# A change to a kernel

A Trainium2 kernel in raw Bass. Each change is traced through the code before it is run; then its result is given, and at the end why.

## The inputs

From the reference program:

~~~python
D_MODEL = 1024
BATCH = 1
SEQ = 512
DEPTH = 2
GRID_W = 64
CTX_LEN = 256
HEAD_DIM = 64
GROUP_W = D_MODEL // 4
A_HEADS = GROUP_W // HEAD_DIM
A_KV = A_HEADS // 2
B_HEADS = GROUP_W // HEAD_DIM
B_KV = B_HEADS // 2
F_CH = 64
F_GROUPS = GROUP_W // F_CH
R_HEADS = GROUP_W // HEAD_DIM
MIX_W = 4 * GROUP_W
Q_BLOCK = 128
WINDOW = 128
RET_CHUNK = 128
ROPE_THETA = 10000.0
FF_DIM = -(-8 * D_MODEL // (3 * 256)) * 256
ALPHA = (2.0 * DEPTH) ** 0.25
BETA = (8.0 * DEPTH) ** -0.25
NORM_EPS = 1e-6
NEG_INF = -1e30
F32 = jnp.float32
SPLITS = (A_HEADS * HEAD_DIM, A_KV * HEAD_DIM, A_KV * HEAD_DIM,
          B_HEADS * HEAD_DIM, B_KV * HEAD_DIM, B_KV * HEAD_DIM,
          F_GROUPS * F_CH,
          GROUP_W, GROUP_W, GROUP_W, GROUP_W)
SPLIT_IDX = tuple(int(i) for i in np.cumsum(SPLITS)[:-1])
IN_W = sum(SPLITS)
kernel_name = 'hybrid_parallel_group_dit_block'
_drawn_inputs = setup_inputs
def setup_inputs(seed: int = 0) -> dict:
    key = jax.random.key(seed)
    ks = jax.random.split(key, 20)
    D = D_MODEL
    def nrm(k, shape, s):
        return jax.random.normal(k, shape, F32) * s
    gamma0 = 1.0 - 2.0 ** (-5.0 - jnp.arange(R_HEADS, dtype=F32))
    decay_logit = jnp.log(gamma0 / (1.0 - gamma0))
    return {
        'x': nrm(ks[0], (BATCH, SEQ, D), 1.0),
        'c': nrm(ks[1], (BATCH, D), 1.0),
        'ctx': nrm(ks[2], (BATCH, CTX_LEN, D), 1.0),
        'c_ctx': nrm(ks[3], (D,), 1.0),
        'w_mod': nrm(ks[4], (DEPTH, D, 6 * D), 0.5 * D ** -0.5),
        'b_mod': nrm(ks[5], (DEPTH, 6 * D), 0.02),
        'w_in': nrm(ks[6], (DEPTH, D, IN_W), D ** -0.5),
        'a_q_norm': 1.0 + nrm(ks[7], (DEPTH, HEAD_DIM), 0.02),
        'a_k_norm': 1.0 + nrm(ks[8], (DEPTH, HEAD_DIM), 0.02),
        'b_sink': nrm(ks[9], (DEPTH, B_HEADS), 0.5),
        'f_mix': nrm(ks[10], (DEPTH, F_GROUPS, F_CH, F_CH), F_CH ** -0.5),
        'r_decay': decay_logit[None, None, :] + nrm(ks[11], (DEPTH, 2, R_HEADS), 0.05),
        'r_gn_w': 1.0 + nrm(ks[12], (DEPTH, GROUP_W), 0.02),
        'w_out': nrm(ks[13], (DEPTH, MIX_W, D), BETA * MIX_W ** -0.5),
        'ln1_w': 1.0 + nrm(ks[14], (DEPTH, D), 0.02),
        'ln1_b': nrm(ks[15], (DEPTH, D), 0.02),
        'w_gate_up': nrm(ks[16], (DEPTH, D, 2 * FF_DIM), D ** -0.5),
        'w_down': nrm(ks[17], (DEPTH, FF_DIM, D), BETA * FF_DIM ** -0.5),
        'ln2_w': 1.0 + nrm(ks[18], (DEPTH, D), 0.02),
        'ln2_b': nrm(ks[19], (DEPTH, D), 0.02),
    }
def setup_inputs(seed=0):
    import zlib
    import numpy as np
    out = dict(_drawn_inputs(seed))
    spreads = {}
    factors = {'ctx': 3.921,
     'c_ctx': 2.954,
     'b_mod': 5.306,
     'a_q_norm': 33.922,
     'a_k_norm': 29.09,
     'b_sink': 25.64,
     'r_gn_w': 51.831}
    for name, (base, spread) in spreads.items():
        noise = np.random.default_rng([zlib.crc32(name.encode()), seed]).standard_normal(out[name].shape)
        drawn = base * np.exp(spread * noise) if base else spread * noise
        out[name] = __import__('jax').numpy.asarray(drawn.astype(out[name].dtype))
    for name, factor in factors.items():
        out[name] = (out[name] * factor).astype(out[name].dtype)
    return out
~~~

## The kernel

This version passes the check below. Parts that the changes do not touch are left out, as marked.

~~~python
from contextlib import ExitStack
import numpy as np
import concourse.bass as bass
from concourse import mybir
ALU = mybir.AluOpType
ACT = mybir.ActivationFunctionType
F32 = mybir.dt.float32
R32 = mybir.dt.float32r
AX = mybir.AxisListType.X
P = 128
D = 1024
DEPTH = 2
CTX, SEQ = 256, 512
TOK = CTX + SEQ
NT = TOK // P
CT = CTX // P
HD = 64
FF = 2816
FC = FF // P
HALF = FC // 2
KC = D // P
# ... lines 22 to 25 left out
RING = 8
LAT = list(range(CT, NT))
ALL = list(range(NT))
# ... lines 29 to 43 left out
    for key in order:
# ... lines 45 to 61 left out
    for half, items in FFN_MODS.items():
# ... lines 63 to 70 left out
FFN_WHEN = ffn_plan()
# ... lines 72 to 103 left out
def build(nc, x, c, ctx_in, c_ctx, w_mod, b_mod, w_in, a_q_norm, a_k_norm, b_sink, f_mix, r_decay,
# ... lines 105 to 107 left out
    with stack:
# ... lines 109 to 117 left out
        act_hi = place("act_hi", [P, KC, TOK], R32)
        HI_END = at[0]
        act_lo = place("act_lo", [P, KC, TOK], R32)
# ... lines 121 to 125 left out
        ring_hi = place("ring_hi", [P, RING, 512], R32)
        ring_lo = place("ring_lo", [P, RING, 512], R32)
        PR = at[0]
# ... lines 129 to 166 left out
        hbuf = place("hbuf", [P, 2, D], offset=PR + 48128)
# ... lines 168 to 185 left out
        mod_col = place("mod_col", [P, 4, KC, 2])
# ... lines 187 to 199 left out
        ps = stack.enter_context(nc.psum_tensor("ps", [P, 8, 512], F32))
        sems = {}
        def sem(*name):
            key = "_".join(str(n) for n in name)
            if key not in sems:
                sems[key] = stack.enter_context(nc.semaphore(key))
            return sems[key]
# ... lines 207 to 210 left out
        w_hi, w_ready, ring_used, mod_used = sem("w_hi"), sem("w_ready"), sem("ring_used"), sem("mod_used")
# ... lines 212 to 219 left out
        def tiles_of(l):
            return ALL if l < DEPTH - 1 else LAT
        def block_tiles(l, b):
            return tiles_of(l) if b == 2 else ALL
        def token_parts(l):
            return [(0, 384), (384, 384)] if l < DEPTH - 1 else [(CTX, SEQ)]
# ... lines 226 to 229 left out
        def unit_release_wait(e, u):
            _, n, slots, mods, _ = UNITS[u]
            if n:
                e.wait_ge(w_ready, slots)
# ... lines 234 to 239 left out
        def col_slots(item):
            l, seg, i = item
            b = MOD_BLOCKS[seg][i]
            which = b // 2 if seg == "modA" else b // 2 - 1
            return (mod_col[:, which, 4 * (b % 2):4 * (b % 2) + 4, 0:streams_of(item)],
                    b_col[:, 48 * l + 4 * b:48 * l + 4 * b + 4].unsqueeze(2).to_broadcast([P, 4, streams_of(item)]))
        GATE_NO = {(l, seg, i): 4 * l + 2 * s + i for l in range(DEPTH) for s, seg in enumerate(("modG", "modC")) for i in range(2)}
# ... lines 247 to 255 left out
        def acc_wait(e, l, seg, p, n, nt, last_slot):
            if n == nt - 1:
                e.wait_ge(ring_used, last_slot + 1)
            else:
                need(e, seg + "_acc", l, p * (nt - 1) + n + 1)
        def win_last_slot(l, b):
# ... lines 262 to 267 stand in the diff
                return hs_hi[:, s, :], hs_lo[:, s, :]
            s = ((p - 2) * HALF + j) % 8
            return act_hi[:, s, :], act_lo[:, s, :]
        def hid_slot_wait(e, l, p, j):
            n, depth = (p % 2) * HALF + j, 3 if p < 2 else 8
            if n >= depth:
                m = n - depth
                e.wait_ge(ring_used, dn_slot(l, p - p % 2 + m // HALF, m % HALF) + 1)
            elif p >= 2:
                e.wait_ge(ring_used, SLOT0[(l, "dn1")])
        def attn_pairs(l):
            pairs = []
            for g in "AB":
                for t in tiles_of(l):
                    if t < CT:
                        keys = [0, 1]
                    elif g == "A":
                        keys = ALL
                    else:
                        keys = [0, 1] + [k for k in (t - 1, t, t + 1) if CT <= k < NT]
# ... lines 288 to 291 left out
        def chunks_to(l, i, which=(0, 1, 2)):
            return sum(c in which for pair in attn_pairs(l)[:i] for c in range(chunks(pair)))
        def attn_columns(l):
            return {4 * n + 6: item for n, item in enumerate(FILL[:4])} if l == 0 else {}
        def ret_items(l):
            items = []
            for c in range(2):
                items += [(c, s, True) for s in ALL]
                if l < DEPTH - 1:
                    items += [(c, s, False) for s in range(CT)]
# ... lines 302 to 308 left out
        def ffn_acc(half, n):
            items = FFN_MODS[half]
            return n % 3 if half == (0, 1) else 0 if items[n][1] != "modC" else 1 + items[n][2]
        def ffn_sum_chunk(half, n):
            last = max(f for f in range(HALF) for _, m, _, part in FFN_WHEN[half][f] if m == n and part == 3)
            return last + 3
        def ffn_units_to(half, n):
            return max(u for f in range(HALF) for u, m, _, _ in FFN_WHEN[half][f] if m == n) + 1
        def norm_cols(key):
            return (key[0], "modB") if key[1] == 1 else (key[0] + 1, "modA")
# ... lines 319 to 333 stand in the diff
            nt, blocks = len(tiles_of(l)), [len(block_tiles(l, b)) for b in range(4)]
            n_attn, n_ret, need_ctx = len(attn_pairs(l)), len(ret_items(l)), l < DEPTH - 1
            return {
                "win_acc": sum(blocks) - 4, "gate_silu": 2 * len(token_parts(l)), "wout_acc": 2 * (nt - 1), "dn_acc": 4 * (nt - 1),
                "pre_ready": sum(blocks), "post_ready": sum(blocks), "qk_T": sum(blocks),
                "qk_read": sum(blocks), "ssq_ready": NT, "rms_sd": NT, "qkw_in": 32 if l == 0 else 48, "qkw_set": 1,
# ... lines 340 to 343 left out
                "g_done": 1, "g_ready": 1, "ab_done": nt, "ab_ready": nt, "four_done": 4 if need_ctx else 2,
# ... lines 345 to 347 left out
                "gn_var": 2, "gn_sd_ready": 2, "y_ready": 2, "y_hi": 2, "y_lo": 2, "norm_in": 64, "silu_ready": 2 * HALF, "hid_ready": 2 * HALF,
                "hid_hi": 4 * HALF, "hid_split": 4 * HALF, "wout_read": 2 * nt, "dn_read": 4 * nt,
            }[name]
        def need(e, name, l, n):
            before = NORMS[:NORMS.index(l)] if isinstance(l, tuple) else range(l)
            e.wait_ge(sem(name), n + sum(signals(name, k) for k in before))
        block = stack.enter_context(nc.Block())
        @block.sync
        def _(sp):
# ... lines 357 to 377 left out
            for l, seg in ORDER:
# ... lines 379 to 395 left out
                elif seg[:3] == "win":
                    first = int(seg == "win2")
# ... lines 398 to 422 left out
            for n, t in enumerate(LAT):
                sp.wait_ge(sem("x_ready"), n + 1)
                sp.dma_start(out[0, (t - CT) * P:(t - CT + 1) * P, :], X[:, t, :]).then_inc(sem("out_sent"), 16)
            sp.wait_ge(sem("out_sent"), 16 * len(LAT))
        @block.gpsimd
        def _(pool):
            def split(g, par, j, n_hi):
                nc.gpsimd.tensor_scalar(ring_hi[:, g % RING, :], stage[:, par, j * 512:(j + 1) * 512], 1.0, 0.0,
                                        ALU.mult, ALU.add).then_inc(w_hi, 1)
                pool.wait_ge(w_hi, n_hi)
                nc.gpsimd.tensor_tensor(ring_lo[:, g % RING, :], stage[:, par, j * 512:(j + 1) * 512],
                                        ring_hi[:, g % RING, :].bitcast(F32), ALU.subtract).then_inc(w_ready, 1)
            def attention(l):
                pairs = attn_pairs(l)
                for i, (g, t, b, _) in enumerate(pairs):
                    ch, c = 2 * "AB".index(g) + b, slice(t * P, (t + 1) * P)
# ... lines 439 to 464 stand in the diff
                        if g0 >= RING:
# ... lines 466 to 473 stand in the diff
            def product(o, a_hi, a_lo, b_hi, b_lo, first, last):
                nc.tensor.matmul(o, a_hi, b_hi, start=first, stop=False)
                nc.tensor.matmul(o, a_hi, b_lo, start=False, stop=False)
                return nc.tensor.matmul(o, a_lo, b_hi, start=False, stop=last)
# ... lines 478 to 543 left out
            def transposes(key, n):
                need(pe, "xn_ready", key, n + 1)
                if n > 0:
                    need(pe, "h_ready", key, n)
                    if shared_modulation(key, n - 1):
                        nt = len(tiles_of(key[0]))
                        need(pe, "h_half", key, signals("h_half", key) - (nt - n))
                for k in range(KC):
                    mm = nc.tensor.transpose(ps[:, 6 + k // 4, (k % 4) * P:(k % 4 + 1) * P], xn[:, n % 2, k * P:(k + 1) * P],
                                             ident[:, :])
                mm.then_inc(sem("xn_T"), 1)
            def project(l):
                g = SLOT0[(l, "win")]
                key = (l - 1, 2)
                tp = [0]
                def tpose(b, n, t):
                    nc_ = {0: 3, 1: 3, 2: 4, 3: 2}[b]
                    need(pe, "post_ready", l, pre_count(l, b, n))
                    if tp[0] >= 2:
                        need(pe, "qk_read", l, tp[0] - 1)
                    for k in range(nc_):
                        src = post[:, tp[0] % 2, k * P:(k + 1) * P]
# ... lines 566 to 581 stand in the diff
                                    need(pe, "pre_ready", l, pre_count(l, b - 1, pb.index(t)))
                                else:
                                    pb = block_tiles(l, b - 2)
                                    need(pe, "pre_ready", l, pre_count(l, b - 2, pb.index(t)))
                            s = slice(t * P, (t + 1) * P)
                            mm = product(ps[:, t, :], act_hi[:, j, s], act_lo[:, j, s],
                                         ring_hi[:, g % RING, :], ring_lo[:, g % RING, :], j == 0, j == KC - 1)
                            if n == len(tiles) - 1:
                                mm.then_inc(ring_used, 1)
                            elif j == KC - 1:
                                mm.then_inc(sem("win_acc"), 1)
# ... lines 593 to 604 left out
                for j in range(4):
                    pe.wait_ge(w_ready, g + 1)
# ... lines 607 to 614 left out
                    mm.then_inc(ring_used, 1)
# ... lines 616 to 618 left out
            def attention(l):
# ... lines 620 to 624 left out
                def scores(i):
# ... lines 626 to 640 left out
                    last = [None, None]
# ... lines 642 to 653 left out
                    last[0].then_inc(sem("scores_a_ready"), 1)
                    last[1].then_inc(sem("scores_b_ready"), 1)
# ... lines 656 to 762 left out
            def retention(l):
                items = ret_items(l)
                per = len(items) // 2
                half = [slice(0, HD), slice(HD, P)]
# ... lines 767 to 796 left out
            def mix_out(l):
                tiles = tiles_of(l)
                nt = len(tiles)
# ... lines 800 to 804 left out
                for j in range(8):
                    pe.wait_ge(w_ready, g + 1)
# ... lines 807 to 810 left out
                    for n, t in enumerate(tiles):
# ... lines 812 to 814 left out
                        if n == nt - 1:
                            mm.then_inc(ring_used, 1)
# ... lines 817 to 821 left out
                    elif j == 1:
                        spread(l, 1)
                    elif j == 4:
                        need(pe, "gn_sd_ready", l, 2)
                        mod_gates(l, "modG", 6)
                last_pass(l, key, tiles, "wout", 1, g, 8, lambda j, s: (act_hi[:, j, s], act_lo[:, j, s]), None)
            def last_pass(l, key, tiles, seg, p, g, m, left, ready):
                nt = len(tiles)
                for n, t in enumerate(tiles):
                    s = slice(t * P, (t + 1) * P)
                    if m == 8:
                        need(pe, seg + "_read", l, (p - 1) * nt + n + 1)
                    for j in range(8):
                        if n == 0:
                            pe.wait_ge(w_ready, g + j + 1)
                            if ready:
                                ready(j)
                        a_hi, a_lo = left(j, s)
                        mm = product(ps[:, t, :], a_hi, a_lo, ring_hi[:, (g + j) % RING, :],
                                     ring_lo[:, (g + j) % RING, :], j == 0 and m == 8, j == 7)
                        if n == nt - 1:
                            mm.then_inc(ring_used, 1)
                        elif j == 7:
# ... lines 845 to 853 stand in the diff
                g0 = SLOT0[(l, seg)]
                f0 = fh * HALF
                def chunk(g, f):
                    bank = 4 * (f % 2)
                    if f >= 2:
                        need(pe, "hid_ready", l, f0 + f - 1)
                    for n, item in enumerate(FFN_MODS[(l, fh)]):
                        if item in COL_NO and ffn_sum_chunk((l, fh), n) == f:
                            pe.wait_ge(ffn_mod_used, ffn_units_to((l, fh), n))
                            column_sums(item, mod_acc_ffn[:, ffn_acc((l, fh), n), :, :], bank + 3, 384 + 16 * (COL_NO[item] % 2))
                    for j in range(4):
                        pe.wait_ge(w_ready, g + j + 1)
                        for q in range(2):
                            k = 2 * j + q
                            for gu in range(2):
                                w = slice(q * 256 + gu * P, q * 256 + (gu + 1) * P)
                                wh, wl = ring_hi[:, (g + j) % RING, w], ring_lo[:, (g + j) % RING, w]
                                for r in range(parts):
                                    o = ps[:, bank + 2 * gu + r, 0:width]
# ... lines 873 to 884 stand in the diff
                    if item in COL_NO and ffn_sum_chunk((l, fh), n) >= HALF:
                        pe.wait_ge(ffn_mod_used, ffn_units_to((l, fh), n))
                        column_sums(item, mod_acc_ffn[:, ffn_acc((l, fh), n), :, :], 6 + COL_NO[item] % 2, 384)
                    elif item in GATE_NO:
                        pe.wait_ge(ffn_mod_used, ffn_units_to((l, fh), n))
                        gate_sums(item, mod_acc_ffn[:, ffn_acc((l, fh), n), :, :], 4 + item[2])
            def down(l, fh):
                tiles = tiles_of(l)
                nt = len(tiles)
                for dh in range(2):
                    p = 2 * fh + dh
                    n_outer = 3 if p == 3 else HALF
                    for j in range(n_outer):
# ... lines 898 to 900 left out
                        pe.wait_ge(w_ready, g + 1)
                        need(pe, "hid_split", l, p * HALF + j + 1)
                        a_hi, a_lo = hid_slot(p, j)
                        for n, t in enumerate(tiles):
                            if j == 0:
                                if dh == 0:
                                    need(pe, "hid_ready", l, (fh + 1) * HALF)
# ... lines 908 to 912 left out
                            if n == nt - 1:
                                mm.then_inc(ring_used, 1)
# ... lines 915 to 922 left out
            nc.tensor.transpose(ps[:, 2, 0:2 * KC], c_row[:, :], ident[0:2 * KC, 0:2 * KC]).then_inc(sem("c_T"), 1)
# ... lines 924 to 951 left out
        def _(act):
# ... lines 953 to 959 left out
            def mod_gates(l, seg, bank):
                for i, b in enumerate(MOD_BLOCKS[seg]):
# ... lines 962 to 965 left out
                                     ACT.Copy).then_inc(gate_read, 1)
            def norm_steps(key, tiles):
                last = key == (DEPTH - 1, 2)
                nt = len(tiles)
                which = 0 if key[1] != 1 else 1
                if not last:
                    act.wait_ge(col_read, cols_done(*norm_cols(key)))
                for step in range(nt + 5):
                    for s in (5, 3, 4, 2, 1) if step > nt else (5, 4, 3, 2, 1):
                        n = step - s + 1
                        if not 0 <= n < nt:
                            continue
                        t = tiles[n]
                        stream = 0 if t >= CT else 1
                        if s == 1:
                            need(act, "var1", key, n + 1)
                            a.activation(st[:, t, 14:15], st[:, t, 13:14], ACT.Sqrt, bias=eps[:, :]).then_inc(sem("sd1"), 1)
                        elif s == 2 and not last:
                            need(act, "var2", key, n + 1)
                            a.activation(st[:, t, 31:32], st[:, t, 30:31], ACT.Sqrt, bias=eps[:, :]).then_inc(sem("sd2"), 1)
                        elif s == 3 and not last:
                            need(act, "scale2", key, n + 1)
                            if n >= 2:
                                need(act, "xn_T", key, n - 1)
                            a.activation(xn[:, n % 2, :], X[:, t, :], ACT.Identity, bias=st[:, t, 33:34],
                                         scale=st[:, t, 32:33]).then_inc(sem("xn_ready"), 1)
                        elif s == 4 and not last:
                            need(act, "xn_T", key, n + 1)
                            if n >= 2:
                                wait_low(act, key, n - 2)
                            for k in range(4 if shared_modulation(key, n) else 0, KC):
                                ins = a.activation(hbuf[:, n % 2, k * P:(k + 1) * P], ps[:, 6 + k // 4, (k % 4) * P:(k % 4 + 1) * P],
                                                   ACT.Identity, bias=mod_col[:, 2 * which, k, stream:stream + 1],
                                                   scale=mod_col[:, 2 * which + 1, k, stream:stream + 1])
                            ins.then_inc(sem("h_ready"), 1)
                        elif s == 5 and not last:
# ... lines 1002 to 1004 left out
                            a.activation(act_hi[:, :, t * P:(t + 1) * P], hbuf[:, n % 2, :].rearrange("p (k t) -> p k t", k=KC),
                                         ACT.Copy).then_inc(sem("h_hi"), 1)
            def project(l):
# ... lines 1008 to 1024 left out
                for b in range(4):
# ... lines 1026 to 1033 left out
                    for n, t in enumerate(tiles):
                        if n == len(tiles) - 1:
                            act.wait_ge(ring_used, win_last_slot(l, b) + 1)
                        else:
                            need(act, "win_acc", l, sum(len(block_tiles(l, q)) - 1 for q in range(b)) + n + 1)
# ... lines 1039 to 1050 left out
                act.wait_ge(ring_used, win_last_slot(l, 4) + 1)
                for c in range(2):
                    for r, (c0, width) in enumerate(token_parts(l)):
                        a.activation(gate_ret[:, c, c0:c0 + width], ps[:, 2 * c + r, 0:width], ACT.Silu).then_inc(sem("gate_silu"), 1)
# ... lines 1055 to 1123 left out
            def fourier(l):
# ... lines 1125 to 1130 left out
                for n, t in enumerate(tiles):
                    need(act, "ab_done", l, n + 1)
                    a.activation(four_ab[:, t, :], ps[:, n % 4, :], ACT.Copy,
                                 scale=1.0 if t >= CT else (SEQ / CTX) ** 0.5).then_inc(sem("ab_ready"), 1)
# ... lines 1135 to 1149 left out
                for n in range(4 if need_ctx else 2):
                    ch = n % 2
                    if need_ctx and n < 2:
                        a.activation(act_hi[:, 4 + ch, 0:CTX], ps[:, 5, ch * 256:(ch + 1) * 256], ACT.Copy).then_inc(sem("four_hi"), 1)
                    else:
                        a.activation(act_hi[:, 4 + ch, CTX:TOK], ps[:, 6 + ch, :], ACT.Copy).then_inc(sem("four_hi"), 1)
            def group_norm(l, c):
                items = ret_items(l)
                parts = [(slice(CTX, TOK), 4 + 2 * c)] + ([(slice(0, CTX), 5 + 2 * c)] if l < DEPTH - 1 else [])
                live = slice(0 if l < DEPTH - 1 else CTX, TOK)
                need(act, "ret_values", l, len(items) // 2 * (c + 1))
                for cols, bank in parts:
# ... lines 1162 to 1166 left out
                for cols, bank in parts:
# ... lines 1168 to 1171 left out
                for cols, bank in parts:
# ... lines 1173 to 1175 left out
                a.activation(act_hi[:, 6 + c, live], gn_x[:, live], ACT.Copy).then_inc(sem("y_hi"), 1)
            def load_norm(l, w, b):
                act.dma_start(bc[:, 2, :], w[l].partition_broadcast(P)).then_inc(sem("norm_in"), 16)
                act.dma_start(bc[:, 3, :], b[l].partition_broadcast(P)).then_inc(sem("norm_in"), 16)
            def gate_half(l, fh):
# ... lines 1181 to 1192 stand in the diff
                    for n, (_, u, _, (ml, seg, i), part) in enumerate(units):
                        if (units[n - 2][0] if n >= 2 else -1) != done:
                            continue
                        if u >= 2:
                            act.wait_ge(ffn_mod_used, u - 1)
                        b = MOD_BLOCKS[seg][i]
                        src = w_mod[ml, part * 2 * P:(part * 2 + 2) * P, b * 512:(b + 1) * 512]
                        act.dma_start(mod_stage[:, u % 2, :, :], src.rearrange("(k p) c -> p k c", p=P)).then_inc(ffn_mod_in[u % 2], 16)
                if fh == 1:
# ... lines 1202 to 1208 stand in the diff
                need(act, "hid_ready", l, (fh + 1) * HALF)
                for p in (2 * fh, 2 * fh + 1):
                    for j in range(HALF):
                        if p == 0 and j == 3:
# ... lines 1213 to 1215 left out
            act.dma_start(c_row[0:KC, :], c[0].rearrange("(k p) -> k p", p=P)).then_inc(c_in, 16)
            act.dma_start(c_row[KC:2 * KC, :], c_ctx.rearrange("(k p) -> k p", p=P)).then_inc(c_in, 16)
            act.dma_start(b_rows[:, :], b_mod.rearrange("l (k p) -> (l k) p", p=P)).then_inc(sem("b_in"), 16)
            act.dma_start(ident[:, :], tab["ident"]).then_inc(ident_in, 16)
            for i in range(2):
                act.dma_start(X[:, CT + 2 * i:CT + 2 * i + 2, :],
                              x[0, 2 * i * P:(2 * i + 2) * P, :].rearrange("(t p) d -> p t d", p=P)).then_inc(x_in[i], 16)
            act.dma_start(X[:, 0:CT, :], ctx_in[0].rearrange("(t p) d -> p t d", p=P)).then_inc(x_in[2], 16)
# ... lines 1224 to 1230 left out
            a.activation(c_row[:, :], c_row[:, :], ACT.Silu).then_inc(sem("c_row_ready"), 1)
# ... lines 1232 to 1235 left out
            a.activation(c_silu[:, :, :], ps[:, 2, 0:2 * KC].rearrange("p (s k) -> p s k", s=2), ACT.Copy).then_inc(c_ready, 1)
# ... lines 1237 to 1245 left out
            def modulate(k):
                cols, s0 = slice(CTX, TOK), slice(0, CTX)
                a.activation(xnT[:, k, cols], xnT[:, k, cols], ACT.Identity, bias=mod_col[:, 0, k, 0:1], scale=mod_col[:, 1, k, 0:1])
                a.activation(xnT[:, k, s0], xnT[:, k, s0], ACT.Identity, bias=mod_col[:, 0, k, 1:2],
                             scale=mod_col[:, 1, k, 1:2]).then_inc(sem("start_h"), 1)
                act.wait_ge(sem("start_h"), k + 1)
                a.activation(act_hi[:, k, :], xnT[:, k, :], ACT.Copy).then_inc(sem("start_hi"), 1)
# ... lines 1253 to 1275 left out
            act.wait_ge(sem("start_raw_a"), NT)
            act.wait_ge(sem("start_raw_d"), NT)
# ... lines 1278 to 1285 left out
            for l in range(DEPTH):
                tiles = tiles_of(l)
                nt = len(tiles)
# ... lines 1289 to 1318 left out
        def _(dve):
# ... lines 1320 to 1326 left out
            def done(ins, name):
                raised[name] = raised.get(name, 0) + 1
                ins.then_inc(sem(name), 1)
                dve.wait_ge(sem(name), raised[name])
            def low(dst, src, high):
                return v.tensor_tensor(dst, src, high.bitcast(F32), ALU.subtract)
            def residual(l, seg, p, n, t, nt, last_slot, half, fresh):
                acc_wait(dve, l, seg, p, n, nt, last_slot)
# ... lines 1335 to 1337 left out
                cols = slice(half * 512, half * 512 + 512)
                link(v.tensor_tensor(y, y, bc[:, 0 if t >= CT else 1, cols], ALU.mult))
                if fresh:
                    ins = v.scalar_tensor_tensor(X[:, t, cols], X[:, t, cols], ALPHA, y, ALU.mult, ALU.add)
                else:
                    ins = v.tensor_tensor(X[:, t, cols], X[:, t, cols], y, ALU.add)
                done(ins, seg + "_read")
            def half_stats(t, o, h):
                return v.bn_stats(st[:, t, o + 6 * h:o + 6 * h + 6], X[:, t, h * 512:(h + 1) * 512])
            def variance(t, o, signal):
                done(v.bn_aggr(st[:, t, o + 12:o + 14], st[:, t, o:o + 12]), signal)
            def norm_steps(key, tiles, first):
                last = key == (DEPTH - 1, 2)
                which = 0 if key[1] != 1 else 1
# ... lines 1352 to 1367 stand in the diff
                                wait_low(dve, key, n - 2)
                            stream = 0 if t >= CT else 1
                            for k in range(4):
                                ins = v.tensor_scalar(hbuf[:, n % 2, k * P:(k + 1) * P], ps[:, 6, k * P:(k + 1) * P],
                                                      mod_col[:, 2 * which + 1, k, stream:stream + 1],
                                                      mod_col[:, 2 * which, k, stream:stream + 1], ALU.mult, ALU.add)
                            done(ins, "h_half")
                        if s == 0 and first:
                            first(n, t)
                            link(half_stats(t, 0, 1))
                            variance(t, 0, "var1")
                        elif s == 1:
                            if first:
                                need(dve, "sd1", key, n + 1)
# ... lines 1382 to 1384 left out
                                link(v.scalar_tensor_tensor(X[:, t, :], X[:, t, :], st[:, t, 12:13], bc[:, 2, :],
                                                            ALU.subtract, ALU.mult))
                                ins = v.scalar_tensor_tensor(X[:, t, :], X[:, t, :], st[:, t, 15:16], bc[:, 3, :],
                                                             ALU.mult, ALU.add)
                                if last:
                                    done(ins, "x_ready")
# ... lines 1391 to 1393 left out
                            link(half_stats(t, 17, 1))
                            variance(t, 17, "var2")
                        elif s == 2 and not last:
                            need(dve, "sd2", key, n + 1)
                            link(v.reciprocal(st[:, t, 32:33], st[:, t, 31:32]))
                            done(v.scalar_tensor_tensor(st[:, t, 33:34], st[:, t, 29:30], -1.0, st[:, t, 32:33],
                                                        ALU.mult, ALU.mult), "scale2")
            def project(l):
                tp = [0]
                def by_head(q):
                    return q[:, 0:256].rearrange("p (a b d) -> p a b d", a=2, b=2)
                def by_key_head(q):
                    return q[:, 0:256].rearrange("p (b a d) -> p a b d", a=2, b=2)
                def rotate(dst, src, heads, grid, t):
                    table = (rope_grid if grid else rope_seq)[:, t - CT, :, :]
# ... lines 1409 to 1411 left out
                    pat = "p (h a s d) -> p h a s d"
                    sw = dict(a=axes, s=2, d=part)
                    t5 = tmp2[:, 0:n].rearrange(pat, **sw)
                    s5 = src.rearrange(pat, **sw)
                    sin = table[:, 1, :].rearrange("p (a s d) -> p a s d", **sw)
                    for s in range(2):
                        ins = v.tensor_tensor(t5[:, :, :, s, :], s5[:, :, :, 1 - s, :],
                                              sin[:, :, s, :].unsqueeze(1).to_broadcast([P, heads, axes, part]), ALU.mult)
                    link(ins)
                    link(v.tensor_tensor(s3, s3, table[:, 0, :].unsqueeze(1).to_broadcast([P, heads, HD]), ALU.mult))
                    if heads == 6:
                        v.tensor_tensor(by_key_head(dst), by_head(src), by_head(tmp2), ALU.add)
                        return v.tensor_tensor(dst[:, 256:384], src[:, 256:384], tmp2[:, 256:384], ALU.add)
                    return v.tensor_tensor(dst, src, tmp2[:, 0:n], ALU.add)
                def arrange(b, n, t):
                    lat = t >= CT
# ... lines 1428 to 1431 left out
                    if b == 0:
# ... lines 1433 to 1440 left out
                        ins = v.tensor_tensor(dst[:, 256:384].rearrange("p (h d) -> p h d", d=HD),
# ... lines 1442 to 1483 left out
            def ffn_terms(half, f):
                for u, n, item, part in FFN_WHEN[half][f]:
                    acc = mod_acc_ffn[:, ffn_acc(half, n), :, :]
                    dve.wait_ge(ffn_mod_in[u % 2], 16 * (u // 2 + 1))
                    if part == 0:
                        for m in range(n):
                            if ffn_acc(half, m) == ffn_acc(half, n):
                                summed_wait(dve, FFN_MODS[half][m])
# ... lines 1492 to 1498 left out
            def attention(l):
# ... lines 1500 to 1520 left out
                def normalize(i):
# ... lines 1522 to 1524 left out
                    v.tensor_tensor(o_nrm[:, i % 2, :], o_raw[:, i % 2, 0:P], o_raw[:, i % 2, P:2 * P],
                                    ALU.mult).then_inc(sem("o_norm"), 1)
# ... lines 1527 to 1576 left out
            def retention(l):
# ... lines 1578 to 1580 left out
                def decays(i):
# ... lines 1582 to 1585 left out
                    for a in range(2):
# ... lines 1587 to 1589 left out
                        else:
                            k = s - CT if lat else s
                            d = strip[c][:, a, 384 - P * k:384 - P * k + n]
                        v.tensor_tensor(decayed[:, i % 2, a, 0:n], ps[:, 2 * (i % 2) + a, 0:n], d,
                                        ALU.mult).then_inc(sem("decayed_ready"), 1)
                def scaled(c):
                    need(dve, "gn_sd_ready", l, c + 1)
                    link(v.reciprocal(gn_sd[:, live], gn_sd[:, live]))
                    link(v.scalar_tensor_tensor(gn_sd[:, live], gate_ret[:, c, live], gn_w[:, c:c + 1], gn_sd[:, live],
                                                ALU.mult, ALU.mult))
                    done(v.tensor_tensor(gn_x[:, live], gn_x[:, live], gn_sd[:, live], ALU.mult), "y_ready")
                def scaled_low(c):
                    need(dve, "y_hi", l, c + 1)
                    done(low(act_lo[:, 6 + c, live], gn_x[:, live], act_hi[:, 6 + c, live]), "y_lo")
# ... lines 1604 to 1606 left out
                    if i == len(items) - 2:
                        scaled(0)
                scaled_low(0)
                scaled(1)
                scaled_low(1)
# ... lines 1612 to 1622 stand in the diff
                    for n, item in enumerate(FFN_MODS[(l, fh)]):
                        if item in COL_NO and ffn_sum_chunk((l, fh), n) == f:
# ... lines 1625 to 1631 stand in the diff
            def down_low(l, fh):
                tiles = tiles_of(l)
                nt = len(tiles)
                cols = slice(0 if l < DEPTH - 1 else CTX, TOK)
                def lows(p, js):
                    for j in js:
                        hi_, lo_ = hid_slot(p, j)
                        need(dve, "hid_hi", l, p * HALF + j + 1)
                        done(low(lo_[:, cols], hid[:, j, cols], hi_[:, cols]), "hid_split")
                p = 2 * fh
                lows(p, range(HALF))
                lows(p + 1, range(2))
                for n, t in enumerate(tiles):
                    residual(l, "dn", p, n, t, nt, dn_slot(l, p, HALF - 1), 0, fh == 0)
                    if fh == 1:
                        link(half_stats(t, 0, 0))
                lows(p + 1, range(2, HALF))
                if fh == 0:
                    for n, t in enumerate(tiles):
                        residual(l, "dn", p + 1, n, t, nt, dn_slot(l, p + 1, HALF - 1), 1, True)
# ... lines 1652 to 1693 left out
            for l in range(DEPTH):
                tiles = tiles_of(l)
                nt = len(tiles)
# ... lines 1697 to 1702 left out
                last = SLOT0[(l, "wout")] + 7
# ... lines 1704 to 1742 left out
~~~

## The check

Each version is built for the chip and then run in the instruction-level simulator with its race detector on. The run must end, and the outputs must be finite and agree with the reference within bounds. A version can fail by a data race, a semaphore race, a deadlock, NaN or inf, wrong values, a read of memory that it has not written, or a refusal by the build. The simulator fills memory that was never written with NaN and refuses most reads of bytes that still belong to an earlier tile.

## Change 1, to the kernel above

~~~diff
--- before.py
+++ after.py
@@ -262,6 +262,15 @@
             return SLOT0[(l, "win")] + (8 * b + 7 if b < 4 else 35)
         def dn_slot(l, p, j):
             return SLOT0[(l, f"dn{p // 2}")] + (p % 2) * HALF + j
+        def gate_banks(l, fh, f):
+            parts, e = len(token_parts(l)), f % 2
+            if (fh, f) == (0, 1):
+                return slice(4, 3 + 2 * parts, 2), slice(5, 4 + 2 * parts, 2)
+            return slice(4 * e, 4 * e + parts), slice(4 * e + 2, 4 * e + 2 + parts)
+        def half_place(l, f, gu, r):
+            if l < DEPTH - 1:
+                return ps[:, 4 + gu + 2 * r if f else 2 * gu + r, 0:384], slice(r * 384, (r + 1) * 384)
+            return ps[:, 4 + gu if f else 2 * gu, r * 256:(r + 1) * 256], slice(CTX + r * 256, CTX + (r + 1) * 256)
         def hid_slot(p, j):
             if p < 2:
                 s = (p * HALF + j) % 3
@@ -319,15 +328,14 @@
         def norm_tiles(key):
             return len(tiles_of(key[0]))
         def wait_low(e, key, n):
-            first = norm_tiles(key) - 2
-            need(e, "act_ready", key, n + 1) if n < first else need(e, "last_ready", key, n - first + 1)
+            need(e, "low_ready", key, n + 1)
         def shared_modulation(key, n):
             return n >= len(tiles_of(key[0])) - 2
         NORMS = [(l, w) for l in range(DEPTH) for w in (1, 2)]
         def signals(name, l):
             if isinstance(l, tuple):
-                if name in ("act_ready", "last_ready"):
-                    return 0 if l == (DEPTH - 1, 2) else 2 if name[0] == "l" else len(tiles_of(l[0])) - 2
+                if name == "low_ready":
+                    return 0 if l == (DEPTH - 1, 2) else len(tiles_of(l[0]))
                 if name == "h_half":
                     return 0 if l == (DEPTH - 1, 2) else 2
                 return len(tiles_of(l[0]))
@@ -439,26 +447,12 @@
                     need(pool, "o_hi", l, i + 1)
                     nc.gpsimd.tensor_tensor(act_lo[:, ch, c], o_nrm[:, i % 2, :], act_hi[:, ch, c].bitcast(F32),
                                             ALU.subtract).then_inc(sem("o_lo"), 1)
-            def norm_low(key, n, t):
-                c = slice(t * P, (t + 1) * P)
-                need(pool, "h_hi", key, n + 1)
-                nc.gpsimd.tensor_tensor(act_lo[:, :, c], hbuf[:, n % 2, :].rearrange("p (k t) -> p k t", k=KC),
-                                        act_hi[:, :, c].bitcast(F32), ALU.subtract).then_inc(sem("act_ready"), 1)
-            norm_before = {(l, "win"): (l - 1, 2) for l in range(1, DEPTH)}
-            norm_before.update({(l, "gu0"): (l, 1) for l in range(DEPTH)})
             for l, seg in ORDER:
                 u0, g0 = UNIT0[(l, seg)], SLOT0[(l, seg)]
                 if seg == "wout":
                     attention(l)
                 if seg in MOD_BLOCKS or seg == "modS":
                     continue
-                lows = []
-                if (l, seg) in norm_before:
-                    key = norm_before[(l, seg)]
-                    tiles = tiles_of(key[0])
-                    lows = [(key, n, t) for n, t in enumerate(tiles[:-2])]
-                    while len(lows) > 1:
-                        norm_low(*lows.pop(0))
                 for n in SEGMENTS[seg]:
                     unit_wait(pool, u0)
                     for j in range(n):
@@ -466,8 +460,6 @@
                             pool.wait_ge(ring_used, g0 - 7)
                         split(g0, u0 % 2, j, g0 + 1)
                         g0 += 1
-                        if lows and j % 2:
-                            norm_low(*lows.pop(0))
                     u0 += 1
         @block.tensor
         def _(pe):
@@ -566,16 +558,29 @@
                         mm = nc.tensor.transpose(ps[:, 6 + tp[0] % 2, k * P:(k + 1) * P], src, ident[:, :])
                     mm.then_inc(sem("qk_T"), 1)
                     tp[0] += 1
-                for b in range(4):
+                if l > 0:
+                    for n, t in enumerate(ALL):
+                        wait_low(pe, key, n)
+                        for j in range(8):
+                            pe.wait_ge(w_ready, g + j + 1)
+                            s = slice(t * P, (t + 1) * P)
+                            mm = product(ps[:, t, :], act_hi[:, j, s], act_lo[:, j, s],
+                                         ring_hi[:, (g + j) % RING, :], ring_lo[:, (g + j) % RING, :], j == 0, j == KC - 1)
+                            if n == NT - 1:
+                                mm.then_inc(ring_used, 1)
+                            elif j == KC - 1:
+                                mm.then_inc(sem("win_acc"), 1)
+                        if n + 2 < NT:
+                            transposes(key, n + 2)
+                    g += 8
+                for b in range(1 if l else 0, 4):
                     tiles = block_tiles(l, b)
                     for j in range(8):
                         pe.wait_ge(w_ready, g + 1)
                         for n, t in enumerate(tiles):
-                            if l == 0 and b == 0:
+                            if b == 0:
                                 if n == 0:
                                     pe.wait_ge(sem("start_lo"), j + 1)
-                            elif j == 0 and b == 0:
-                                wait_low(pe, key, n)
                             elif j == 0:
                                 pb = block_tiles(l, b - 1)
                                 if t in pb:
@@ -845,9 +850,6 @@
                             mm.then_inc(sem(seg + "_acc"), 1)
                     if n >= 4 and key != (DEPTH - 1, 2):
                         transposes(key, n - 4)
-                if key != (DEPTH - 1, 2):
-                    for n in range(max(nt - 4, 0), nt):
-                        transposes(key, n)
             def gate_up(l, fh):
                 lo_col, width, parts = (0, 384, 2) if l < DEPTH - 1 else (CTX, 512, 1)
                 seg = f"gu{fh}"
@@ -873,12 +875,35 @@
                                     s = slice(lo_col + r * width, lo_col + (r + 1) * width)
                                     mm = product(o, wh, wl, act_hi[:, k, s], act_lo[:, k, s], k == 0, k == 7)
                         mm.then_inc(ring_used, 1)
+                def half(f, r):
+                    for j in range(4):
+                        g = g0 + 4 * f + j
+                        pe.wait_ge(w_ready, g + 1)
+                        for q in range(2):
+                            k = 2 * j + q
+                            for gu in range(2):
+                                w = slice(q * 256 + gu * P, q * 256 + (gu + 1) * P)
+                                o, s = half_place(l, f, gu, r)
+                                mm = product(o, ring_hi[:, g % RING, w], ring_lo[:, g % RING, w], act_hi[:, k, s], act_lo[:, k, s],
+                                             k == 0, k == 7)
+                        if r:
+                            mm.then_inc(ring_used, 1)
                 if fh == 0:
-                    for n in (len(tiles_of(l)) - 3, len(tiles_of(l)) - 1):
-                        wait_low(pe, (l, 1), n)
+                    key, nt = (l, 1), len(tiles_of(l))
+                    for n in range(max(nt - 4, 0), nt // 2 + 1):
+                        transposes(key, n)
+                    for f in range(2):
+                        wait_low(pe, key, nt // 2 - 1)
+                        need(pe, "wout_read", l, 2 * nt if f else nt + nt // 2)
+                        half(f, 0)
+                        if nt // 2 + 1 + f < nt:
+                            transposes(key, nt // 2 + 1 + f)
+                    wait_low(pe, key, nt - 1)
+                    for f in range(2):
+                        half(f, 1)
                 else:
                     need(pe, "dn_read", l, 2 * len(tiles_of(l)))
-                for f in range(HALF):
+                for f in range(0 if fh else 2, HALF):
                     chunk(g0 + 4 * f, f)
                 need(pe, "hid_ready", l, f0 + HALF - 1)
                 for n, item in enumerate(FFN_MODS[(l, fh)]):
@@ -1181,12 +1206,13 @@
                 width, parts = (384, 2) if l < DEPTH - 1 else (512, 1)
                 lo_col = 0 if l < DEPTH - 1 else CTX
                 g0 = SLOT0[(l, f"gu{fh}")]
-                def chunk(e, done, free):
+                def chunk(f, done, free):
+                    e = f % 2
                     act.wait_ge(ring_used, done)
                     if free is not None:
                         need(act, "hid_ready", l, free)
                     ins = a.activation(silu_g[:, e, lo_col:TOK].rearrange("p (r n) -> p r n", r=parts),
-                                       ps[:, 4 * e:4 * e + parts, 0:width], ACT.Silu)
+                                       ps[:, gate_banks(l, fh, f)[0], 0:width], ACT.Silu)
                     ins.then_inc(sem("silu_ready"), 1)
                 units = [(f, *unit) for f in range(HALF) for unit in FFN_WHEN[(l, fh)][f]]
                 def load_mods(done):
@@ -1202,7 +1228,7 @@
                     act.wait_ge(ring_used, g0)
                 load_mods(-1)
                 for f in range(HALF):
-                    chunk(f % 2, g0 + 4 * f + 4, fh * HALF + f - 1 if f >= 2 else None)
+                    chunk(f, g0 + 4 * f + 4, fh * HALF + f - 1 if f >= 2 else None)
                     load_mods(f)
             def down_hi(l, fh):
                 cols = slice(0 if l < DEPTH - 1 else CTX, TOK)
@@ -1352,16 +1378,18 @@
                 if not last:
                     dve.wait_ge(col_read, cols_done(*norm_cols(key)))
                 for step in range(len(tiles) + 4):
-                    for s in (4, 2, 1, 0, 3):
+                    if not last:
+                        for n in (step - 4, step - 3):
+                            if 0 <= n < len(tiles) and n == step - (4 if shared_modulation(key, n) else 3):
+                                need(dve, "h_hi", key, n + 1)
+                                c = slice(tiles[n] * P, (tiles[n] + 1) * P)
+                                done(low(act_lo[:, :, c], hbuf[:, n % 2, :].rearrange("p (k t) -> p k t", k=KC), act_hi[:, :, c]),
+                                     "low_ready")
+                    for s in (2, 1, 0, 3):
                         n = step - s
                         if not 0 <= n < len(tiles):
                             continue
                         t = tiles[n]
-                        if s == 4 and not last and n >= len(tiles) - 2:
-                            need(dve, "h_hi", key, n + 1)
-                            c = slice(t * P, (t + 1) * P)
-                            done(low(act_lo[:, :, c], hbuf[:, n % 2, :].rearrange("p (k t) -> p k t", k=KC), act_hi[:, :, c]),
-                                 "last_ready")
                         if s == 3 and not last and shared_modulation(key, n):
                             need(dve, "xn_T", key, n + 1)
                             if n >= 2:
@@ -1612,11 +1640,11 @@
             def up_half(l, fh):
                 width, parts = (384, 2) if l < DEPTH - 1 else (512, 1)
                 lo_col = 0 if l < DEPTH - 1 else CTX
-                def chunk(e, j):
-                    pat = dict(r=parts)
+                def chunk(j):
+                    e, pat = j % 2, dict(r=parts)
                     done(v.tensor_tensor(hid[:, j, lo_col:TOK].rearrange("p (r n) -> p r n", **pat),
                                     silu_g[:, e, lo_col:TOK].rearrange("p (r n) -> p r n", **pat),
-                                    ps[:, 4 * e + 2:4 * e + 2 + parts, 0:width], ALU.mult), "hid_ready")
+                                    ps[:, gate_banks(l, fh, j)[1], 0:width], ALU.mult), "hid_ready")
                 late = []
                 for f in range(HALF):
                     need(dve, "silu_ready", l, fh * HALF + f + 1)
@@ -1625,7 +1653,7 @@
                             read_columns(item, 4 * (f % 2) + 3, 384 + 16 * (COL_NO[item] % 2))
                         elif item in COL_NO and f == HALF - 1 and ffn_sum_chunk((l, fh), n) >= HALF:
                             late.append(item)
-                    chunk(f % 2, f)
+                    chunk(f)
                     ffn_terms((l, fh), f)
                 for item in late:
                     read_columns(item, 6 + COL_NO[item] % 2, 384)
~~~

### Trace

1. The hunks in order.
 - `gate_banks`, `half_place`: new PSUM maps for the first two chunks of `gu0`.
 - `wait_low`, `signals`: `act_ready` and `last_ready` become one semaphore, `low_ready`, counting every tile of a norm.
 - gpsimd: `norm_low` and its interleaving in the weight split are removed.
 - PE `project`: for l > 0, block 0 runs tile by tile over eight ring slots, with `transposes(key, n + 2)` between tiles.
 - PE `last_pass`: its trailing transposes are removed.
 - PE `gate_up`: `half` is added, with transposes moved in; `chunk` starts at f = 2 for fh = 0.
 - ACT `gate_half` and DVE `up_half`: banks come from `gate_banks`.
 - DVE `norm_steps`: all the norm's `act_lo` subtractions now stand here, at the top of each step, with lag 4 for the last two tiles and lag 3 for the others.

2. PSUM maps. With parts = 2, `half_place` gives f = 0 banks 0 and 2 (r = 0), then 1 and 3. For f = 1 it gives 4 and 5, then 6 and 7. `gate_banks` for (0, 1) gives slices 4:7:2 = {4, 6} for gate and 5:8:2 = {5, 7} for up, which match. With parts = 1, f = 1 uses banks 4 and 5, columns r*256, again matching. In that case the r = 1 group starts in the same bank after the r = 0 group is complete. A new start clears bits and leaves data, as the Trainium skill's PSUM page states, so r = 0 keeps its values.

3. Do the transposes in banks 6 and 7 clash with half(1, 1)? That call follows `wait_low(pe, key, nt - 1)`. `low_ready` for the last tile follows its `h_hi`, whose activation reads the `hbuf` filled from those banks. The printed chain orders the reads first. Lines 1002 to 1004, the rest of the wait before `h_hi`, are left out.

4. Ring slots. `half` uses slots g0 to g0+7, eight in all, and raises `ring_used` only for r = 1, in slot order. The tile-outer block in `project` also holds exactly eight slots and raises `ring_used` on the last tile. RING is 8, so the splits for those eight slots do not need a slot of the same group freed.

5. Removal on gpsimd. The waits that go are the `h_hi` needs inside `norm_low`. Readers now use `low_ready`, raised by `done(low(act_lo[:, :, c], ...), "low_ready")`. Its totals are nt per norm and 0 for the last norm, matching `if not last`. DVE elementwise on SBUF operands is legal, and the same `low` form was already used there.

6. DVE schedule against ACT schedule, key (0, 1), nt = 6. DVE maps n = step - s: s = 2 raises `scale2`, s = 1 raises `var2`, s = 0 raises `var1`. ACT maps n = step - s + 1: s = 5 raises `h_hi`, s = 4 `h_ready`, s = 3 `xn_ready`, s = 2 `sd2`, s = 1 `sd1`. So `h_hi` for tile n is issued at ACT step n + 4.

7. DVE trips by hand.
 - Step 0: var1(0).
 - Step 1: var2(0), var1(1).
 - Step 2: scale2(0), var2(1), var1(2).
 - Step 3 begins with the new loop, n in (-1, 0). For n = 0, `shared_modulation` asks 0 >= 4, false, so the test is 0 == 3 - 3, true. DVE therefore executes `need(dve, "h_hi", key, 1)` before anything else in step 3.
 At this point `scale2` stands at 1, `var2` at 2 and `var1` at 3.

8. ACT trips.
 - Step 0: sd1(0).
 - Step 1: sd2(0), sd1(1).
 - Step 2: s = 3, n = 0 needs scale2 >= 1, which is met, and raises xn_ready(0); then s = 2, n = 1 needs var2 >= 2, met; s = 1, n = 2 needs var1 >= 3, met.
 - Step 3: s = 5 has n = -1 and is skipped; s = 4, n = 0 needs xn_T and raises h_ready; s = 3, n = 1 runs `need(act, "scale2", key, n + 1)` with value 2.
 The first `h_hi` is issued only at step 4.

9. Can scale2 reach 2 while DVE waits? scale2(1) is raised at DVE step 3, s = 2, which lies after the `h_hi` wait of step 7. ACT is an in-order queue and cannot skip from step 3 to step 4. ACT waits for scale2 = 2, and DVE waits for h_hi = 1. Even without that wait, ACT step 3 needs var2 = 3 and var1 = 4, both raised later in DVE step 3.

10. Can another path raise `h_hi` early? The printed raiser is the s = 5 branch only; the start of layer 0 uses `start_hi` instead. Reordering with (5, 3, 4, 2, 1) applies only for step > nt and does not alter step 3. Lines 1002 to 1004 precede the activation in that branch and cannot move it to an earlier step.

11. Why the earlier form did not lock. DVE took only shared tiles with n = step - 4, so at step S it waited for `h_hi` of tile S - 4, at the front of ACT step S, which needs DVE steps only up to S - 1. The other tiles were subtracted on gpsimd, whose `h_hi` wait held up no statistics. The lag of 3 at the head of a step breaks this by one step.

12. PE side of the same point. transposes(0) comes after tile index 4 of `last_pass`, whose `wout_read` waits concern the earlier pass, so xn_T reaches 1 and ACT does arrive at the blocked wait. With no xn_ready(1), PE then blocks in transposes(1) after tile index 5.

13. Weighing. The bank maps, ring slots and counts hold on the printed lines. The cycle between DVE step 3 and ACT step 3 depends on no timing and arises at the first norm after the output projection of layer 0. The forecast is a deadlock: `h_hi` and `scale2` are expected to wait on each other for ever.

Verdict before the run: it deadlocks (chance of passing: 3 in 100).

### Result

The version deadlocked.

~~~text
DeadlockException: Deadlock detected!
simulate(): machine quiescent with 26 timeline(s) still parked — deadlock:
  core 0 I-12291: parked on SemWait { wait: SyncWait { sync_type: semaphore, id: 213, ant_name: Some("scale2"), wait_mode: sem_ge_imm, wait_value: Some(2), wait_reg: None }, receive_overhead_ns: 8 }
  core 0 I-14448: parked on SemWait { wait: SyncWait { sync_type: semaphore, id: 214, ant_name: Some("h_hi"), wait_mode: sem_ge_imm, wait_value: Some(1), wait_reg: None }, receive_overhead_ns: 7 }
  core 0 I-222: parked on SemWait { wait: SyncWait { sync_type: semaphore, id: 111, ant_name: Some("w_ready"), wait_mode: sem_ge_imm, wait_value: Some(64), wait_reg: None }, receive_overhead_ns: 0 }
[cut]
~~~

## Trying a fix

Steps 7 to 9 found it: h_hi >= 1 is DVE's step 3 wait, and scale2 >= 2 is ACT's. The w_ready 64 wait looks secondary; the message is cut. The lag-3 choice set it off. Lag 4 for every tile places each subtraction after the preceding DVE step's statistics, still on DVE.

~~~diff
--- before.py
+++ after.py
@@ -1379,11 +1379,10 @@
                     dve.wait_ge(col_read, cols_done(*norm_cols(key)))
                 for step in range(len(tiles) + 4):
-                    if not last:
-                        for n in (step - 4, step - 3):
-                            if 0 <= n < len(tiles) and n == step - (4 if shared_modulation(key, n) else 3):
-                                need(dve, "h_hi", key, n + 1)
-                                c = slice(tiles[n] * P, (tiles[n] + 1) * P)
-                                done(low(act_lo[:, :, c], hbuf[:, n % 2, :].rearrange("p (k t) -> p k t", k=KC), act_hi[:, :, c]),
-                                     "low_ready")
+                    n = step - 4
+                    if not last and 0 <= n < len(tiles):
+                        need(dve, "h_hi", key, n + 1)
+                        c = slice(tiles[n] * P, (tiles[n] + 1) * P)
+                        done(low(act_lo[:, :, c], hbuf[:, n % 2, :].rearrange("p (k t) -> p k t", k=KC), act_hi[:, :, c]),
+                             "low_ready")
                     for s in (2, 1, 0, 3):
                         n = step - s
~~~

At DVE step S, h_hi of tile S - 4 heads ACT step S and needs statistics only through DVE step S - 1. ACT reuses hbuf at step S after low_ready of tile S - 5, also already raised. The loop still reaches the last tile, so totals stay nt. PE's moved transposes follow available tiles for six and four tiles. The remaining risk is a race or wrong value in the new PE order or left-out waits, previously hidden. Chance of passing: 80 in 100.

The patched version passed the check.

The run confirms that lag 4 for every tile clears the deadlock and hides no second fault in this check; the patched version was not run on a chip. The patch cures the fault and keeps the subtractions on DVE. It gives up the three-step lag of the unshared tiles. By the printed lines, the subtraction of unshared tile n could instead stand at the end of DVE step n + 3, after that step's statistics, and keep that lag; this was not run. The bank maps and the new PE order passed only together with the rest.

## Why change 1 failed

The rule is that a wait in an in-order queue may ask only for a signal whose producer needs nothing that stands behind the wait. The lag of 3 at the head of a DVE step breaks it, by `n = step - s` on DVE against `n = step - s + 1` on ACT. Before the change, gpsimd waited for the unshared tiles, and DVE waited only at lag 4. By the code and the Trainium skill's hang page, which names unsatisfiable semaphore waits as a cause, a chip would likely hang too (not run).

The trace in hindsight. The forecast was right, and steps 7 to 9 decided it. Step 10 looks for raisers of `h_hi` among the printed lines only; the deadlock shows that no hidden path helped. Step 11 named the lag, and the patched version, which alters only that, bears it out. Step 12, where PE blocks in `transposes(1)`, was not seen in the message. By step 12 the failing run stopped before `gate_up`, so it did not test the bank maps of steps 2 and 3; the patched version ran them, and the ring slots of step 4, and passed.

To carry over. When a change adds or moves a wait on another engine's result in a software-pipelined loop, write down the step, and the place in it, at which each in-order queue raises and awaits each semaphore, and check that the awaited signal needs from the waiting queue only what that queue raises before the wait.
